# A change to a kernel

A Trainium2 kernel in raw Bass. Each change is traced through the code before it is run; then its result is given, and at the end why.

## The inputs

From the reference program:

~~~python
D_MODEL = 1024
BATCH = 1
SEQ = 1024
DEPTH = 1
DEC_BATCH = 8
DEC_SEQ = 8
PAST_LEN = 4096
PAGE_SIZE = 128
BRANCH_WIDTH = 512
N_BRANCH = 3
A_HEADS = 8
A_NOPE = 64
A_ROPE = 32
A_QK = A_NOPE + A_ROPE
A_VDIM = BRANCH_WIDTH // A_HEADS
KV_LORA = 256
Q_LORA = 384
ROPE_BASE = 10000.0
Q_BLOCK = 128
B_HEADS = 8
B_EXPAND = 128
B_VDIM = BRANCH_WIDTH // B_HEADS
B_FDIM = B_HEADS * B_EXPAND
HGRN_CHUNK = 32
N_MEM = 256
C_HEADS = 4
C_HDIM = BRANCH_WIDTH // C_HEADS
EPS = 1e-6
SPLITS = (Q_LORA, KV_LORA, A_ROPE, BRANCH_WIDTH, B_FDIM, B_FDIM, BRANCH_WIDTH, BRANCH_WIDTH,
          BRANCH_WIDTH, BRANCH_WIDTH, N_BRANCH * D_MODEL)
D_IN = sum(SPLITS)
kernel_name = "hybrid_mla_hgrn2_memxattn_gated_step"
_drawn_inputs = setup_inputs
def setup_inputs(seed: int = 0) -> dict:
    key = jax.random.key(seed)
    ks = jax.random.split(key, 24)
    f32 = jnp.float32
    n_pages = PAST_LEN // PAGE_SIZE
    n_used = DEC_BATCH * n_pages
    n_phys = n_used + n_used // 4
    def nrm(k, shape, sc):
        return jax.random.normal(k, shape, f32) * sc
    def gain(k, shape):
        return 1.0 + 0.1 * jax.random.normal(k, shape, f32)
    page_table = jax.random.permutation(ks[5], n_phys)[:n_used].reshape(DEC_BATCH, n_pages).astype(jnp.int32)
    return {
        "x_prompt": nrm(ks[0], (BATCH, SEQ, D_MODEL), 1.0),
        "x_sample": nrm(ks[1], (DEC_BATCH, DEC_SEQ, D_MODEL), 1.0),
        "mem_prompt": nrm(ks[2], (BATCH, N_MEM, D_MODEL), 1.0),
        "cache_kv_latent": nrm(ks[3], (DEPTH, n_phys, PAGE_SIZE, KV_LORA), 1.0),
        "cache_k_rope": nrm(ks[4], (DEPTH, n_phys, PAGE_SIZE, A_ROPE), 1.0),
        "page_table": page_table,
        "state_hgrn": nrm(ks[6], (DEPTH, DEC_BATCH, B_HEADS, B_EXPAND, B_VDIM), 0.5),
        "cache_mem_k": nrm(ks[7], (DEPTH, DEC_BATCH, N_MEM, C_HEADS, C_HDIM), 1.0),
        "cache_mem_v": nrm(ks[8], (DEPTH, DEC_BATCH, N_MEM, C_HEADS, C_HDIM), 1.0),
        "g_norm": gain(ks[9], (DEPTH, D_MODEL)),
        "w_in": nrm(ks[10], (DEPTH, D_MODEL, D_IN), D_MODEL ** -0.5),
        "g_q_lora": gain(ks[11], (DEPTH, Q_LORA)),
        "w_uq": nrm(ks[12], (DEPTH, Q_LORA, A_HEADS, A_QK), Q_LORA ** -0.5),
        "g_kv_lora": gain(ks[13], (DEPTH, KV_LORA)),
        "w_uk": nrm(ks[14], (DEPTH, KV_LORA, A_HEADS, A_NOPE), KV_LORA ** -0.5),
        "w_uv": nrm(ks[15], (DEPTH, KV_LORA, A_HEADS, A_VDIM), KV_LORA ** -0.5),
        "lb_logits": nrm(ks[16], (DEPTH + 1, B_FDIM), 1.0),
        "g_hgrn_out": gain(ks[17], (DEPTH, B_VDIM)),
        "g_mem_norm": gain(ks[18], (DEPTH, D_MODEL)),
        "w_mem_kv": nrm(ks[19], (DEPTH, D_MODEL, 2 * BRANCH_WIDTH), D_MODEL ** -0.5),
        "w_branch": nrm(ks[20], (DEPTH, N_BRANCH, BRANCH_WIDTH, D_MODEL), BRANCH_WIDTH ** -0.5),
        "w_out": nrm(ks[21], (DEPTH, D_MODEL, D_MODEL), D_MODEL ** -0.5),
        "g_final": gain(ks[22], (D_MODEL,)),
    }
def setup_inputs(seed=0):
    import zlib
    import numpy as np
    out = dict(_drawn_inputs(seed))
    spreads = {}
    factors = {'cache_kv_latent': 6.839,
     'cache_k_rope': 8.0,
     'g_q_lora': 8.0,
     'cache_mem_k': 5.263,
     'cache_mem_v': 4.138}
    for name, (base, spread) in spreads.items():
        noise = np.random.default_rng([zlib.crc32(name.encode()), seed]).standard_normal(out[name].shape)
        drawn = base * np.exp(spread * noise) if base else spread * noise
        out[name] = __import__('jax').numpy.asarray(drawn.astype(out[name].dtype))
    for name, factor in factors.items():
        out[name] = (out[name] * factor).astype(out[name].dtype)
    return out
~~~

## The kernel

This version passes the check below. Parts that the changes do not touch are left out, as marked.

~~~python
from contextlib import ExitStack
import concourse.bass as bass
from concourse import mybir
F32 = mybir.dt.float32
F32R = mybir.dt.float32r
I32 = mybir.dt.int32
BF16 = mybir.dt.bfloat16
ALU = mybir.AluOpType
ACT = mybir.ActivationFunctionType
AX = mybir.AxisListType
D = 1024
DC = D // 128
TP = 1024
NB, NS = 8, 8
TN = NB * NS
T = TP + TN
TILES = TP // 128
# ... lines 18 to 22 left out
HB, VB = 8, 64
# ... lines 24 to 28 left out
C_F, C_QB, C_I, C_ZB, C_QC, C_ZC, C_G = 1184, 2208, 3232, 3744, 4256, 4768, 5280
# ... lines 30 to 34 left out
    def __init__(self, eng, sem, base=0):
        self.eng, self.sem, self.base, self.n = eng, sem, base, 0
# ... lines 37 to 40 left out
def build(nc, x_prompt, x_sample, mem_prompt, lat_pool, rope_pool, page_table, state_in, mem_k, mem_v,
# ... lines 42 to 45 left out
    with ctx:
        WORDS = 53200
        with nc.sbuf_tensor("sb", [128, WORDS], F32) as sb:
# ... lines 49 to 58 left out
        def sem(name):
            sems.append(nc.alloc_semaphore(name))
            return sems[-1]
# ... lines 62 to 85 left out
        gate = keep.take(3 * 4, T)
# ... lines 87 to 140 left out
        tiles += [(x_sample.rearrange("b t d -> (b t) d"), TN, hT, TP, gn)]
# ... lines 142 to 288 left out
        def masked(high, x):
            return nc.vector.tensor_scalar(high.bitcast(I32), x.bitcast(I32), -4096, None, ALU.bitwise_and)
        def flat(w):
            return w.rearrange("p c e -> p (c e)")
# ... lines 293 to 303 left out
        s_z = [sem(f"gate_slab_loaded{i}") for i in range(3)]
# ... lines 305 to 314 left out
        with nc.Block() as block:
            @block.sync
            def _(sp):
                def first_gate(n):
                    sp.dma_start(gateRaw, w_cols[:, :, C_ZA + 128 * n:C_ZA + 128 * n + 128]).then_inc(s_z[n], 16)
# ... lines 320 to 342 left out
            def _(act):
# ... lines 344 to 347 left out
                def high_part(c):
                    act.wait_ge(s_hl, c + 1)
                    n = T if c < DC else DC * 128
                    nc.scalar.copy(highStageR[c % 2][:, 0:n], highStage[c % 2][:, 0:n]).then_inc(s_hh, 1)
# ... lines 352 to 355 left out
                for n, (dst, _, _) in enumerate(chunk_dst):
# ... lines 357 to 361 left out
                    for x, src in zip(token_pieces(dst), spans(4 * (n % 2), rows, r0)):
                        ins = nc.scalar.copy(x, src)
# ... lines 364 to 369 left out
                def memory(n):
                    act.wait_ge(s_mkv, n + 1)
                    nc.scalar.copy((mkNat if n < 2 else mvNat)[:, n % 2, :], bank(3 + 4 * (n % 2))).then_inc(s_mkv_ev, 1)
# ... lines 373 to 377 left out
                for i in range(1, TILES, 2):
                    act.wait_ge(s_nt, i + 1)
                    nc.scalar.copy(natural[i], bank(4 + i % 4, n=KVL + ROPE)).then_inc(s_nt_ev[1], 1)
            @block.vector
            def _(dve):
                chain = Chain(dve, s_v2)
                for c in range(DC):
                    if c >= 2:
                        dve.wait_ge(s_hd[c % 2], 32 * (c // 2))
                    masked(highStage[c % 2], hT[:, c, :]).then_inc(s_hm, 1)
                    dve.wait_ge(s_hm, c + 1)
                    nc.vector.tensor_tensor(lowStageR[c % 2], hT[:, c, :], highStage[c % 2], ALU.subtract).then_inc(s_hl, 1)
                for n in range(2):
                    dve.wait_ge(s_hd[n], 32 * DC // 2)
                    dve.wait_ge(s_z[n], 16)
                    high, low = highStage[n][:, 0:DC * 128], lowStageR[n][:, 0:DC * 128]
                    masked(high, flat(gateRaw)).then_inc(s_hm, 1)
                    dve.wait_ge(s_hm, DC + n + 1)
                    nc.vector.tensor_tensor(low, flat(gateRaw), high, ALU.subtract).then_inc(s_hl, 1)
# ... lines 397 to 416 left out
                chain.link(nc.vector.tensor_copy(ckvNewT, ckvT[:, :, TP:T]))
                nc.vector.tensor_copy(kpeNewT[0:32, :], kT[64:96, TP:T]).then_inc(s_kpe, 1)
# ... lines 419 to 484 left out
        oT = work.take(4, TP)
# ... lines 486 to 499 left out
        kT3 = [kT] + [work.take(TP) for _ in range(3)]
# ... lines 501 to 557 left out
        ITEMS4 = 16
        work = Arena(after_mem, after_attn_in)
        hHigh_at = work.at
        hLowR = [rounded(f"h_low{c}", c * T, 1, T)[:, 0, :] for c in range(DC)]
        hHighR = [rounded(f"h_high{c}", hHigh_at + c * T, 1, T)[:, 0, :] for c in range(DC)]
        high4_at = [after_prob, after_prob + DC * 128, after_oNat + DC * 128]
        low4_at = [after_hm - 2 * DC * 128, after_hm - DC * 128, after_oNat]
        zLow = [Arena(at, WORDS).take(DC, 128) for at in low4_at]
        zLowR = [rounded(f"gate_weights_low{i}", at, DC, 128) for i, at in enumerate(low4_at)]
        zHigh = [Arena(at, WORDS).take(DC, 128) for at in high4_at]
        zHighR = [rounded(f"gate_weights_high{i}", at, DC, 128) for i, at in enumerate(high4_at)]
        second_high_at = gate_at + 4 * T
        secondHighR = rounded("second_gate_weights_high", second_high_at, DC, 128)
        qc_at = WORDS - HC * T
        qcT = Arena(qc_at, WORDS).take(HC, T)
# ... lines 573 to 579 stand in the diff
        s_ze = sem("gate_evacuated")
        LAST_PAIR = STEPS3 * (PAIRS3 - 1)
        with nc.Block() as block:
            @block.sync
            def _(sp):
                for i in range(TILES + 1):
                    rows = 128 if i < TILES else TN
                    sp.wait_ge(s_nt_ev[i % 2], i // 2 + 1)
                    if i < TILES:
                        lat, pe_ = lat_p[0, 0, 128 * i:128 * i + 128, :], rope_p[0, 0, 128 * i:128 * i + 128, :]
                    else:
                        lat, pe_ = (a[0].rearrange("b t c -> (b t) c") for a in (lat_s, rope_s))
                    sp.dma_start(lat, natural[i][0:rows, 0:KVL]).then_inc(s_st, 16)
                    sp.dma_start(pe_, natural[i][0:rows, KVL:KVL + ROPE]).then_inc(s_st, 16)
                for c in range(DC):
                    sp.dma_start(hLowR[c].bitcast(F32), lD[:, c, :]).then_inc(s_hr, 16)
                for n in range(2):
                    sp.dma_start(flat(zLowR[n]).bitcast(F32), zD[1][:, n, :]).then_inc(s_hr, 16)
# ... lines 598 to 605 left out
                for n in range(2):
                    sp.dma_start(flat((zHighR[0], secondHighR)[n]).bitcast(F32), zD[0][:, n, :]).then_inc(s_hr, 16)
# ... lines 608 to 617 left out
            def _(act):
                def unit(m, v):
# ... lines 620 to 626 left out
                    elif u == U_QL:
                        act.wait_ge(s_u, UNITS * n + u + 1)
                        nc.scalar.copy(qLat[:, :, :, n, :],
                                       bank(b, n=128).rearrange("p (c b t) -> p c b t", c=2, b=NB)).then_inc(s_ua, 1)
                def low(g):
                    k = min(tile_of(g) + 1, 4) * 128
                    act.wait_ge(s_pt, g + 1)
                    nc.scalar.copy(probT[g % 4][:, 0:k], bank(4, n=k)).then_inc(s_pa, 1)
# ... lines 635 to 638 left out
                for j in range(TILES):
                    act.wait_ge(s_v, j + 1)
                    nc.scalar.copy(vAll[:, j, :], bank(V_BANK[j % 4])).then_inc(s_v_ev, 1)
# ... lines 642 to 661 left out
            def _(dve):
# ... lines 663 to 684 left out
                def rope_keep(n):
                    dve.wait_ge(s_qrot, n + 1)
                    src = qT3[n % 4][64:96, TP:T].rearrange("p (b t) -> p b t", b=NB)
# ... lines 688 to 700 left out
                def out(i):
                    m, j = i // TILES, TILES - 1 - i % TILES
                    dve.wait_ge(s_o, i + 1)
                    nc.vector.tensor_copy(oT[:, m, 128 * j:128 * j + 128], bank(6 + i % 2, n=128)).then_inc(s_oe, 1)
                dve.wait_ge(s_rot, 64)
                nc.vector.tensor_scalar(sinT[96:112, :], sinT[96:112, :], -1.0, None, ALU.mult).then_inc(s_sg3, 1)
                for copy3 in kT3[1:]:
                    nc.vector.tensor_copy(copy3[64:96, 0:TP], kT[64:96, 0:TP]).then_inc(s_kr3, 1)
# ... lines 709 to 744 left out
            def _(pe):
                def unit(m, v):
# ... lines 747 to 769 left out
                    else:
                        wait_unit_out(pe, n, U_WT)
                        wait_unit_out(pe, n, U_Q[-1])
                        for c in range(2):
                            mm = nc.tensor.matmul(bank(b, at=TN * c, n=TN), wkT_h[0:NOPE, c, :],
                                                  qT3[n % 4][0:NOPE, TP:T], start=True, stop=True,
                                                  skip_group_check=True)
                    mm.then_inc(s_u, 1)
                def scores(g):
# ... lines 779 to 787 left out
                    slot = 2 * (g % 2)
                    for b in range(2):
# ... lines 790 to 793 left out
                        mm = nc.tensor.matmul(bank(slot + b, n=cols), q[0:QK, 128 * j:128 * j + 128],
                                              k[0:QK, 512 * b:512 * b + cols], start=True, stop=diag >= 512)
                        if diag < 512:
                            mm = nc.tensor.matmul(bank(slot + b, at=diag, n=128), identB, causalB,
# ... lines 798 to 863 left out
        out4 = [gate[:, n, :] for n in range(8)] + [qcT[:, h, :] for h in range(HC)] + [gate[:, n, :] for n in range(8, 12)]
        def gate_weights(eng, n):
            c0 = first4[n // 4] + 128 * (n % 4)
            eng.dma_start(zLow[n % 3], w_cols[:, :, c0:c0 + 128]).then_inc(s_z[n % 3], 16)
        with nc.Block() as block:
            @block.sync
            def _(sp):
                for n in range(2, ITEMS4):
                    if n >= 3:
                        sp.wait_ge(s_zc, n - 2)
                    gate_weights(sp, n)
                sp.wait_ge(s_hf, 1)
                for b in range(R4):
# ... lines 877 to 897 stand in the diff
                    weights(n)
# ... lines 899 to 906 stand in the diff
                    act.wait_ge(s_zc, n + 1)
                    for x, src in zip(token_pieces(out4[n]), spans(4 * (n % 2))):
                        if 8 <= n < 12:
                            ins = nc.scalar.activation(x, src, ACT.Copy, scale=SCALE_C)
                        else:
                            ins = nc.scalar.activation(x, src, ACT.Silu)
                    ins.then_inc(s_ze, 1)
            @block.tensor
# ... lines 915 to 922 stand in the diff
                        w_high, w_low = secondHighR if n == 1 else zHighR[n % 3], zLowR[n % 3]
                        for part, (w, x) in enumerate(((w_high, high), (w_high, low), (w_low, high))):
                            for s, (t0, tn) in enumerate(TOKEN_SPANS):
                                mm = nc.tensor.matmul(bank(4 * (n % 2) + s, n=tn), w[:, c, :], x[:, t0:t0 + tn],
                                                      start=c == 0 and part == 0, stop=c == DC - 1 and part == 2)
                        if n == ITEMS4 - 1 and c == KEYS_OVER - 1:
                            mm.then_inc(s_hf, 1)
                    mm.then_inc(s_zc, 1)
        work = Arena(base, WORDS)
        LSLOTS = 6
        HS = HA * NS
        G = 8
        PAIRS = NB // 2
# ... lines 936 to 982 left out
        def gather(pool, j):
            p, g, slot = j // G, j % G, j % LSLOTS
            for a in range(2):
                rows = rows_of_page[:, G * (2 * p + a) + g:G * (2 * p + a) + g + 1]
                pool.indirect_dma_start(out=lat[slot][:, a, :], out_offset=None, in_=lat_rows,
                                        in_offset=bass.IndirectOffsetOnAxis(ap=rows, axis=0)).then_inc(s_kv[slot], 16)
                pool.indirect_dma_start(out=rop[slot][:, a, :], out_offset=None, in_=rope_rows,
                                        in_offset=bass.IndirectOffsetOnAxis(ap=rows, axis=0)).then_inc(s_kv[slot], 16)
        work = Arena(after_attn_in, qc_at)
        pc = work.take(3, M)
        pcT = work.take(2, 2, TP)
# ... lines 994 to 1029 left out
        def at_step(q, place):
            return {"maximum": 12, "exponentials": 13, "turn": 14, "turned": 15, "attend": 16, "normalise": 18,
                    "output": 19, "gate": 20}[place] + 12 * q
# ... lines 1033 to 1036 left out
        with nc.Block() as block:
# ... lines 1038 to 1051 left out
            def _(act):
                def turned(n):
# ... lines 1054 to 1057 left out
                    nc.scalar.copy(pcT[:, h % 2, :, 128 * j:128 * j + 128],
                                   bank(4, n=256).rearrange("p (c q) -> p c q", c=2)).then_inc(s_cte, 1)
                def keys(u):
# ... lines 1061 to 1064 left out
                    nc.scalar.copy(dst, bank(5)).then_inc(s_kte, 1)
# ... lines 1066 to 1093 left out
            def _(dve):
# ... lines 1095 to 1101 left out
                def gated(h):
                    dve.wait_ge(s_co, h + 1)
                    g = gate[:, 8 + h, 0:TP]
                    nc.vector.tensor_tensor(g, ps[:, 0:TP], g, ALU.mult).then_inc(s_cg, 1)
                def new_tokens(n, q):
# ... lines 1107 to 1122 left out
                    elif n == at_step(q, "gate"):
                        dve.wait_ge(s_nf, q + 1)
                        for h in range(HC):
                            g = gate[:, 8 + h, TP + 32 * q:TP + 32 * q + 32].rearrange("p (r t) -> p r t", r=R4)
                            o = bank(7 - q).rearrange("p (h r g t) -> p h r g t", h=HC, r=R4, g=HC)[:, h, :, h, :]
                            nc.vector.tensor_tensor(g, o, g, ALU.mult)
                for n in range(NQ):
# ... lines 1130 to 1133 left out
                    if n == 0:
                        dve.wait_ge(s_qx0, 1)
                        for hx in range(HC):
                            nc.vector.tensor_copy(qx[:, hx, :, NS * hx:NS * hx + NS],
                                                  qcT[:, hx, TP:T].rearrange("p (b t) -> p b t", b=NB)).then_inc(s_qx, 1)
# ... lines 1139 to 1273 left out
        with nc.Block() as block:
            @block.sync
            def _(sp):
# ... lines 1277 to 1282 left out
                sp.dma_start(spill[:, 4:8, :], gate[:, 8:12, :]).then_inc(s_spill, 16)
                sp.dma_start(spill[:, 0:4, 0:TP], gate[:, 0:4, 0:TP]).then_inc(s_spill, 16)
# ... lines 1285 to 1289 left out
                sp.dma_start(spill[:, 0:4, TP:T], aNew).then_inc(s_spill, 16)
# ... lines 1291 to 1306 left out
            def _(act):
                for k in range(STEPS + 1):
                    if k - 1 in FIRST_SPLITS:
                        i = FIRST_SPLITS.index(k - 1)
                        act.wait_ge(s_il0, i + 1)
                        nc.scalar.copy(vHighR[i], vHigh[i]).then_inc(s_ih0, 1)
# ... lines 1313 to 1326 left out
                    if k + 1 < STEPS and not is_new(k + 1):
                        j = group_of(k + 1)
                        for c in range(2):
                            act.wait_ge(s_t, 5 * j + c + 1)
                            nc.scalar.copy(latT[:, 0, c, :], bank(c)).then_inc(s_la, 1)
                        act.wait_ge(s_t, 5 * j + 5)
                        nc.scalar.copy(ropT.rearrange("p a t -> p (a t)"), bank(0, n=256)).then_inc(s_la, 1)
            @block.vector
            def _(dve):
# ... lines 1336 to 1385 left out
                nc.vector.tensor_copy(aNew, gate[:, 0:4, TP:T]).then_inc(s_an, 1)
                for k in range(STEPS + 2):
                    if k in FIRST_SPLITS:
# ... lines 1389 to 1391 left out
                        masked(vHigh[i], v).then_inc(s_im0, 1)
                        dve.wait_ge(s_im0, i + 1)
                        nc.vector.tensor_tensor(vLowR[i], v, vHigh[i], ALU.subtract).then_inc(s_il0, 1)
# ... lines 1395 to 1422 left out
            def _(pe):
                def turn(k):
                    j = group_of(k)
                    slot = j % LSLOTS
                    pe.wait_ge(s_kv[slot], 64 * (j // LSLOTS) + 64)
                    for a in range(2):
                        for c in range(2):
                            for i in range(4):
                                mm = nc.tensor.transpose(bank(2 * a + c, at=128 * i, n=128),
                                                         lat[slot][:, a, KVL * i + 128 * c:KVL * i + 128 * c + 128], ident)
                            mm.then_inc(s_t, 1)
                    pe.wait_ge(s_la, 3 * j + 1)
                    for a in range(2):
                        mm = nc.tensor.transpose(bank(0, at=128 * a, n=128), rop[slot][:, a, :], ident)
# ... lines 1437 to 1476 left out
                def attend(k):
# ... lines 1478 to 1485 left out
                    else:
                        slot = group_of(k) % LSLOTS
                        for i in range(4):
                            for a in range(2):
                                mm = nc.tensor.matmul(bank(7, HS, n=KVL, r0=HS * a), pt[:, i, HS * a:HS * a + HS],
                                                      lat[slot][:, a, KVL * i:KVL * i + KVL], start=i == 0, stop=i == 3,
# ... lines 1492 to 1553 left out
        vN = nc.dram_tensor("values", [TP, BW], F32, kind="Internal").ap()
# ... lines 1555 to 1568 left out
        with nc.Block() as block:
            @block.sync
            def _(sp):
# ... lines 1572 to 1580 left out
                for a, c0 in enumerate((C_F, C_QB)):
                    sp.dma_start(wfq[:, a], w_cols[:, :, c0:c0 + 128]).then_inc(s_wfq[a], 16)
# ... lines 1583 to 1587 left out
            def _(act):
                for i in (2, 3):
                    act.wait_ge(s_il, i - 1)
                    nc.scalar.copy(vHighR[i], vHigh[i]).then_inc(s_ih, 1)
                act.wait_ge(s_lm, 2)
                nc.scalar.activation(lt[:, 1:3, :], lt[:, 1:3, :], ACT.Exp).then_inc(s_le, 1)
                for a in range(2):
                    act.wait_ge(s_qlw, a + 1)
                    nc.scalar.copy(flat(wfqHighR[a]), flat(wfqHigh[:, a])).then_inc(s_qh, 1)
                for i in range(TILES + 1):
                    rows = 128 if i < TILES else TN
                    act.wait_ge(s_vp, i + 1)
                    nc.scalar.copy(vB[0:rows, i, :], bank(i % 8, rows)).then_inc(s_ve, 1)
            @block.vector
            def _(dve):
                chain = Chain(dve, s_v7)
                for i in (2, 3):
                    masked(vHigh[i], vslab[:, 2 * i:2 * i + 2, :]).then_inc(s_im, 1)
                    dve.wait_ge(s_im, i - 1)
                    nc.vector.tensor_tensor(vLowR[i], vslab[:, 2 * i:2 * i + 2, :], vHigh[i], ALU.subtract).then_inc(s_il, 1)
# ... lines 1608 to 1618 left out
                for a in range(2):
                    nc.vector.tensor_tensor(lt[:, 1 + a, :], lg[:, a, :], lt[:, 0, :], ALU.subtract).then_inc(s_lm, 1)
# ... lines 1621 to 1626 left out
                chain.link(nc.vector.tensor_tensor(lbv, lt[:, 4, :], lt[:, 1, :], ALU.subtract))
                nc.vector.tensor_scalar(lbc, lbv, -1.0, 1.0, ALU.mult, ALU.add).then_inc(s_v7, 1)
                for a in range(2):
                    dve.wait_ge(s_wfq[a], 16)
                    masked(flat(wfqHigh[:, a]), flat(wfq[:, a])).then_inc(s_qm, 1)
                    dve.wait_ge(s_qm, a + 1)
                    nc.vector.tensor_tensor(flat(wfqLowR[a]), flat(wfq[:, a]), flat(wfqHigh[:, a]), ALU.subtract)\
# ... lines 1634 to 1659 left out
        prod = [None] + [work.take((T if lv <= 3 else TP) >> lv) for lv in range(1, 8)]
# ... lines 1661 to 1671 left out
        ORDER = (1, 0, 2)
# ... lines 1673 to 1724 left out
        def tokens_of(lv):
            return T if lv <= 3 else TP
# ... lines 1727 to 1730 left out
        with nc.Block() as block:
            @block.sync
            def _(sp):
                def load_next(n, a):
                    if n < HB:
                        c0 = (C_F, C_QB)[a] + 128 * n
                    else:
                        c0 = C_G + D * ORDER[2 * (n - HB) + a]
                    sp.wait_ge(s_g, 2 * n - 1 + a)
                    sp.dma_start(wfq[:, a], w_cols[:, :, c0:c0 + 128]).then_inc(s_wfq[a], 16)
# ... lines 1741 to 1782 left out
            def _(act):
                def weights(n, a):
                    act.wait_ge(s_qlw, 2 * n + a + 1)
                    nc.scalar.copy(flat(wfqHighR[a]), flat(wfqHigh[:, a])).then_inc(s_qh, 1)
# ... lines 1787 to 1790 left out
                def gather_left(h, lv):
                    m = 1 << (lv - 1)
                    act.wait_ge(s_uk, 7 * h + lv - 1)
                    nc.scalar.copy(kL.rearrange("p (b r) -> p b r", r=m), pairs(kB[h % 2], m, TP)[:, :, 0, :]).then_inc(s_kl, 1)
                def keep_output(h):
# ... lines 1796 to 1799 left out
                    dst = oR[64 * hh:64 * hh + 64, 0:TP].rearrange("p (j a t) -> p a j t", a=2, t=128)
                    for a in range(2):
                        nc.scalar.copy(dst[:, a], bank(7, 64, r0=64 * a).rearrange("p (j t) -> p j t", t=128))\
                            .then_inc(s_oe8, 1)
                    nc.scalar.copy(oR[64 * hh:64 * hh + 64, TP:T], bank(6, 64, n=TN)).then_inc(s_oe8, 1)
# ... lines 1805 to 1812 left out
                for n in range(HB + 1):
# ... lines 1814 to 1823 left out
                    if runs:
                        weights(n, 1)
# ... lines 1826 to 1834 left out
                    if runs:
# ... lines 1836 to 1840 left out
                        for b in range(NB):
                            ins = nc.scalar.activation(sDec[:, b, :], s0[:, b, :], ACT.Copy,
                                                       scale=prod[3][:, (TP >> 3) + b:(TP >> 3) + b + 1])
# ... lines 1844 to 1846 left out
                        nc.scalar.copy(attC[:, 6].rearrange("p j t -> p (j t)"), bank(level_bank(7), n=256)).then_inc(s_c7, 1)
                        act.wait_ge(s_kn, n)
                        nc.scalar.copy(kN.rearrange("p j k -> p (j k)"), ps[:, 3 * 512:5 * 512]).then_inc(s_kne, 1)
                        nc.scalar.copy(kNs[0:TN, :], bank(5, TN, n=128)).then_inc(s_kne, 1)
                    weights(n + 1, 0)
# ... lines 1852 to 1856 left out
                for i in range(2):
                    act.wait_ge(s_fl, i + 1)
                    nc.scalar.copy(flat(firstHighR[i]), flat(firstHigh[:, i])).then_inc(s_fh, 1)
# ... lines 1860 to 1864 left out
            def _(dve):
# ... lines 1866 to 1876 left out
                def normalise(p):
                    dve.wait_ge(s_sp8, p + 1)
                    nc.vector.tensor_tensor(oR[:, 0:TP], oR[:, 0:TP], ps[:, 3 * 512:5 * 512], ALU.mult).then_inc(s_on8, 1)
                    nc.vector.tensor_tensor(oR[:, TP:T], oR[:, TP:T], bank(5, at=384, n=TN), ALU.mult).then_inc(s_on8, 1)
                def gated(p):
                    dve.wait_ge(s_on8, 2 * p + 2)
                    g = gate[:, 4 + p, :]
                    nc.vector.scalar_tensor_tensor(g, oR, gho, g, ALU.mult, ALU.mult).then_inc(s_og8, 1)
                def weights(n, a):
                    dve.wait_ge(s_wfq[a], 16 * n + 16)
                    masked(flat(wfqHigh[:, a]), flat(wfq[:, a])).then_inc(s_qm, 1)
                    dve.wait_ge(s_qm, 2 * n + a + 1)
                    nc.vector.tensor_tensor(flat(wfqLowR[a]), flat(wfq[:, a]), flat(wfqHigh[:, a]), ALU.subtract)\
                        .then_inc(s_qlw, 1)
                def first_weights():
                    dve.wait_ge(s_fw, 32)
                    dve.wait_ge(s_av, HB - 1)
                    for i in range(2):
                        masked(flat(firstHigh[:, i]), flat(firstLow[:, i])).then_inc(s_fm, 1)
                        dve.wait_ge(s_fm, i + 1)
                        nc.vector.tensor_tensor(flat(firstLowR[i]), flat(firstLow[:, i]), flat(firstHigh[:, i]), ALU.subtract)\
# ... lines 1898 to 1947 left out
                weights(1, 0)
                for n in range(1, HB + 1):
                    h, p = n - 1, norm_pair(n)
                    for lv in range(8):
# ... lines 1952 to 1960 left out
                        if lv == 1:
                            weights(n, 1)
# ... lines 1963 to 1966 left out
                        if lv == 6:
                            weights(n + 1, 0)
# ... lines 1969 to 1988 left out
            def _(pe):
# ... lines 1990 to 2004 left out
                def level(h, lv):
                    n = h + 1
                    q, k = qB[h % 2], kB[h % 2]
                    if lv == 0:
# ... lines 2009 to 2014 left out
                        nc.tensor.matmul(bank(5, TN, 256, TN), k[:, TP:T], q[:, TP:T], start=True, stop=True)
# ... lines 2016 to 2028 left out
                    if lv <= 3:
                        nc.tensor.matmul(bank(b, TN, 256, TN), k[:, TP:T], q[:, TP:T], start=True, stop=True)
# ... lines 2031 to 2076 left out
                def turn_keys(h):
# ... lines 2078 to 2081 left out
                    nc.tensor.transpose(bank(5, TN, n=128), k[:, TP:T], ident).then_inc(s_kn, 1)
# ... lines 2083 to 2090 left out
                def output(h):
# ... lines 2092 to 2096 left out
                    for b in range(NB):
                        nc.tensor.matmul(bank(6, VB, NS * b, NS), s0[:, b, :], q[:, TP + NS * b:TP + NS * b + NS],
# ... lines 2099 to 2146 left out
        ITEMS = 3 * DC
# ... lines 2148 to 2158 left out
        wLow = [Arena(at, WORDS).take(DC + 4, 128) for at in w_low_at]
        wHigh = [Arena(at, WORDS).take(DC + 4, 128) for at in w_high_at]
        wLowR = [rounded(f"weights_low{i}", at, DC + 4, 128) for i, at in enumerate(w_low_at)]
        wHighR = [rounded(f"weights_high{i}", at, DC + 4, 128) for i, at in enumerate(w_high_at)]
        lows = {0: [chunk_at[i] for i in (0, 1, 2, 3)], 2: [chunk_at[i] for i in (17, 18, 19, 8)]}
        highs = {1: [chunk_at[i] for i in (4, 5, 6, 7)], 2: [chunk_at[i] for i in (9, 10, 11, 12)],
                 0: [chunk_at[i] for i in (13, 14, 15, 16)]}
        raw = {br: [Arena(at, WORDS).take(HALF) for at in lows[br]] for br in lows}
        high = {br: [Arena(at, WORDS).take(HALF) for at in highs[br]] for br in highs}
        lowR = {br: [rounded(f"activations_low{br}{j}", at, 1, HALF)[:, 0, :] for j, at in enumerate(lows[br])] for br in lows}
        highR = {br: [rounded(f"activations_high{br}{j}", at, 1, HALF)[:, 0, :] for j, at in enumerate(highs[br])]
                 for br in highs}
        recLowR = [rounded(f"activations_low1{j}", gate_at + (4 + j) * T, 1, T)[:, 0, :] for j in range(4)]
        laterLow = [Arena(gate_at + (4 + 2 * i) * T, gate_end).take(4, 128) for i in range(2)]
        laterHigh = [Arena(gate_at + (5 + 2 * i) * T, gate_end).take(4, 128) for i in range(2)]
        laterLowR = [rounded(f"turn_weights_low{i}", gate_at + (4 + 2 * i) * T, 4, 128) for i in range(2)]
        laterHighR = [rounded(f"turn_weights_high{i}", gate_at + (5 + 2 * i) * T, 4, 128) for i in range(2)]
        s_wg = [sem(f"merge_weights_loaded{i}") for i in range(3)]
        s_wt = [sem(f"turn_weights_loaded{i}") for i in range(2)]
# ... lines 2178 to 2184 stand in the diff
        s_xm = sem("activation_high_masked")
        s_xl = sem("activation_low_ready")
        s_xh = sem("activation_split")
        s_gp = sem("merge_gate_projected")
        s_gs = sem("merge_gate_ready")
        s_bp = sem("branch_projected")
        s_bt = sem("branch_term")
        s_ba = sem("branch_summed")
        EARLY = 4
        early_low = [(2 * c + x) * T for c in range(EARLY) for x in range(2)]
        early_high = [gate_at + (i if i < 4 else i + 4) * T for i in range(2 * EARLY)]
        late_low = [chunk_at[0] + D * i for i in range(DC - EARLY)]
        late_high = [w_high_at[1] + D * i for i in range(3)] + [w_low_at[1]]
        wo = [[Arena(early_low[2 * c + x], WORDS).take(512) for x in range(2)] for c in range(EARLY)]
# ... lines 2199 to 2258 left out
        def split_index(k):
            return sum(in_slot(x) for x in range(k))
        def loads_of(k):
            return sum(1 if x == 2 else 2 for x in range(k + 1) if in_slot(x) and slot_of(x) == slot_of(k))
# ... lines 2263 to 2273 left out
        with nc.Block() as block:
            @block.sync
            def _(sp):
                def branch_rows(br, d):
                    return w_branch[0, br].rearrange("(c p) e -> p c e", p=128)[:, :, 128 * d:128 * d + 128]
                def load(k):
                    half, d, i = where(k)
                    br, slot = ORDER[i], slot_of(k)
                    before = [x for x in range(k) if in_slot(x) and slot_of(x) == slot]
                    if before:
                        sp.wait_ge(s_bp, before[-1] + 1)
                    if k > 2:
                        c0 = C_G + D * br + 128 * d
                        sp.dma_start(wLow[slot][:, 0:DC, :], w_cols[:, :, c0:c0 + 128]).then_inc(s_wg[slot], 16)
                    sp.dma_start(wLow[slot][:, DC:DC + 4, :], branch_rows(br, d)).then_inc(s_wg[slot], 16)
# ... lines 2289 to 2336 left out
                for n in range(4):
                    sp.wait_ge(s_yst[n], 16 * len(range(n, NTT, 4)))
            @block.vector
            def _(dve):
                def split(half, br):
                    if half:
                        dve.wait_ge(s_bp, ITEMS - 2 + ORDER.index(br))
                    for j in range(4):
                        n = chunk_index(half, br, j)
                        if br == 1:
                            x, low = gate[:, 4 + j, of_half(half)], recLowR[j][:, of_half(half)]
                        else:
                            dve.wait_ge(s_raw[br][j], 16 * half + 16)
                            x, low = raw[br][j], lowR[br][j]
# ... lines 2351 to 2365 stand in the diff
                        masked(flat(laterHigh[i]), flat(laterLow[i])).then_inc(s_tm, 1)
                        dve.wait_ge(s_tm, i + 1)
                        nc.vector.tensor_tensor(flat(laterLowR[i]), flat(laterLow[i]), flat(laterHigh[i]), ALU.subtract)\
                            .then_inc(s_tl, 1)
                def consume(k):
                    half, d, i = where(k)
                    dve.wait_ge(s_bp, k + 1)
                    if has_gate(k):
                        dve.wait_ge(s_gs, gates_through(k))
                    if i == 0:
                        out = yT[:, d, of_half(half)]
                    else:
                        out = term[:, i - 1, :]
                        if 16 * half + 2 * d + i - 2 > 0:
                            dve.wait_ge(s_ba, 16 * half + 2 * d + i - 2)
                    src = two(ps[:, 2048 * (k % 2) + 1024:2048 * (k % 2) + 2048])[:, :, 0:HS2]
                    nc.vector.tensor_tensor(two(out), src, two(gate_of(k)), ALU.mult).then_inc(s_bt, 1)
                def output_weights(p):
                    c, x = p // 2, p % 2
                    dve.wait_ge(s_wo[c][x], 16)
                    masked(woHigh[c][x], wo[c][x]).then_inc(s_om, 1)
                    dve.wait_ge(s_om, p + 1)
                    nc.vector.tensor_tensor(woLowR[c][x], wo[c][x], woHigh[c][x], ALU.subtract).then_inc(s_ol2, 1)
                def split_first():
                    dve.wait_ge(s_bp, ITEMS + 2)
                    dve.wait_ge(s_ba, 2 * DC)
                    for i in range(2):
                        y = yT[:, 4 * i:4 * i + 4, 0:128]
                        masked(y0High[i], y).then_inc(s_ym, 1)
                        dve.wait_ge(s_ym, i + 1)
                        nc.vector.tensor_tensor(y0LowR[i], y, y0High[i], ALU.subtract).then_inc(s_yl, 1)
                def split_y(i):
# ... lines 2398 to 2405 left out
                    r, n = tile_rows[i], (i - 1) % 2
                    y = yT[:, :, 128 * i:128 * i + r]
                    masked(yHigh[n][:, :, 0:r], y).then_inc(s_ym, 1)
                    dve.wait_ge(s_ym, i + 2)
                    nc.vector.tensor_tensor(yLowR[n][:, :, 0:r], y, yHigh[n][:, :, 0:r], ALU.subtract).then_inc(s_yl, 1)
                def finish(i):
                    r = tile_rows[i]
                    m = small[0:r, 16 + i:17 + i]
                    dve.wait_ge(s_sq11, i + 1)
                    nc.vector.tensor_scalar(m, small[0:r, i:i + 1], 1.0 / D, EPS, ALU.mult, ALU.add).then_inc(s_ms11, 1)
                    dve.wait_ge(s_rt11, i + 1)
                    nc.vector.reciprocal(m, m).then_inc(s_ri11, 1)
                    dve.wait_ge(s_ri11, i + 1)
# ... lines 2419 to 2445 stand in the diff
                        split_y(1)
# ... lines 2447 to 2454 stand in the diff
                        if p < 2 * EARLY:
                            output_weights(p)
                for p in range(2 * DC - 4, 2 * DC):
                    output_weights(p)
                split_y(2)
                dve.wait_ge(s_gf, 16)
                for i in range(NTT):
                    if i >= 1 and i + 2 < NTT:
                        split_y(i + 2)
                    r = tile_rows[i]
                    dve.wait_ge(s_xr[i % 2], 16 * (i // 2 + 1))
                    dve.wait_ge(s_y, i + 1)
                    if i >= 4:
                        dve.wait_ge(s_yst[i % 4], 16 * (i // 4))
                    nc.vector.tensor_tensor(res[i % 4][0:r], ps[0:r, 1024 * (i % 2):1024 * (i % 2) + D], xr[i % 2][0:r],
                                            ALU.add).then_inc(s_res, 1)
                    if i:
                        finish(i - 1)
                finish(NTT - 1)
            @block.gpsimd
# ... lines 2475 to 2481 stand in the diff
                    half, d, i = where(k)
                    if i == 0:
                        return
                    pool.wait_ge(s_bt, k + 1)
                    if 16 * half + 2 * d + i - 1 > 0:
                        pool.wait_ge(s_ba, 16 * half + 2 * d + i - 1)
                    y = yT[:, d, of_half(half)]
                    nc.gpsimd.tensor_tensor(y, y, term[:, i - 1, :], ALU.add).then_inc(s_ba, 1)
                add(1)
                pool.wait_ge(s_wl, 2)
                low(4)
                for k in range(2, ITEMS - 3):
                    add(k)
                    low(k + 3)
                low(ITEMS + 2)
                add(ITEMS - 2)
                low(ITEMS + 3)
                add(ITEMS - 1)
                low(ITEMS + 4)
                add(ITEMS + 1)
                for k in range(ITEMS + 2, 2 * ITEMS):
                    add(k)
                    if k + 3 < 2 * ITEMS:
                        low(k + 3)
            @block.scalar
            def _(act):
                def split(half, br):
                    for j in range(4):
                        act.wait_ge(s_xl, chunk_index(half, br, j) + 1)
# ... lines 2511 to 2518 stand in the diff
                        nc.scalar.copy(flat(laterHighR[i]), flat(laterHigh[i])).then_inc(s_th, 1)
                def gate_ready(k):
                    act.wait_ge(s_gp, gates_through(k))
                    if has_gate(k - 2):
                        act.wait_ge(s_bt, k - 1)
                    src = two(ps[:, 2048 * (k % 2):2048 * (k % 2) + 1024])[:, :, 0:HS2]
                    nc.scalar.activation(two(sg[k % 2]), src, ACT.Sigmoid).then_inc(s_gs, 1)
                def output_weights(p):
                    c, x = p // 2, p % 2
                    act.wait_ge(s_ol2, p + 1)
                    nc.scalar.copy(woHighR[c][x], woHigh[c][x]).then_inc(s_oh, 1)
                split(0, 1)
                prepare(2)
                split(0, 0)
                gate_ready(2)
                prepare(3)
                split(0, 2)
                gate_ready(3)
                prepare(4)
                for k in range(4, ITEMS):
                    if k + 1 < ITEMS:
                        prepare(k + 1)
# ... lines 2541 to 2544 left out
                prepare(ITEMS + 2)
                split(1, 0)
                prepare(ITEMS + 3)
                split(1, 2)
                prepare(ITEMS + 4)
                for k in range(ITEMS + 2, 2 * ITEMS):
                    if ITEMS + 4 < k + 1 < 2 * ITEMS:
                        prepare(k + 1)
                    gate_ready(k)
                    if k == ITEMS + 4:
                        for i in range(2):
                            act.wait_ge(s_yl, i + 1)
                            nc.scalar.copy(y0HighR[i], y0High[i]).then_inc(s_yh, 1)
# ... lines 2558 to 2560 left out
                def split_y(i):
                    r, n = tile_rows[i], (i - 1) % 2
                    act.wait_ge(s_yl, i + 2)
                    nc.scalar.copy(yHighR[n][:, :, 0:r], yHigh[n][:, :, 0:r]).then_inc(s_yh, 1)
# ... lines 2565 to 2569 left out
                split_y(2)
                for i in range(NTT):
                    if i >= 1 and i + 2 < NTT:
                        split_y(i + 2)
                    r = tile_rows[i]
                    act.wait_ge(s_res, i + 1)
                    if i:
                        act.wait_ge(s_sq11, i)
                    nc.scalar.activation(sqr[0:r, :], res[i % 4][0:r], ACT.Square, accum_out=small[0:r, i:i + 1])\
                        .then_inc(s_sq11, 1)
                    act.wait_ge(s_ms11, i + 1)
                    nc.scalar.activation(small[0:r, 16 + i:17 + i], small[0:r, 16 + i:17 + i], ACT.Sqrt).then_inc(s_rt11, 1)
            @block.tensor
            def _(pe):
# ... lines 2584 to 2590 stand in the diff
                    for c in range(DC):
                        for part, (w, x) in enumerate(((high8, hHigh8R[c]), (high8, hLowR[c]), (low, hHigh8R[c]))):
                            for s in range(2):
                                t0 = HALF * half + HS2 * s
                                mm = nc.tensor.matmul(bank(4 * (k % 2) + s, n=HS2), w[:, c, :], x[:, t0:t0 + HS2],
                                                      start=c == 0 and part == 0, stop=c == DC - 1 and part == 2)
                    mm.then_inc(s_gp, 1)
                def branch_product(k):
                    half, d, i = where(k)
                    br, slot = ORDER[i], slot_of(k)
# ... lines 2601 to 2607 stand in the diff
                    else:
                        low, high4 = firstLowR[i], firstHighR[i]
                    if k >= 2:
                        pe.wait_ge(s_bt, k - 1)
                    for c in range(4):
                        if d == 0:
                            pe.wait_ge(s_xh, chunk_index(half, br, c) + 1)
                        xl = recLowR[c][:, of_half(half)] if br == 1 else lowR[br][c]
                        xh = highR[br][c]
                        for part, (w, x) in enumerate(((high4, xh), (high4, xl), (low, xh))):
                            for s in range(2):
                                mm = nc.tensor.matmul(bank(4 * (k % 2) + 2 + s, n=HS2), w[:, c, :],
                                                      x[:, HS2 * s:HS2 * s + HS2],
                                                      start=c == 0 and part == 0, stop=c == 3 and part == 2)
# ... lines 2622 to 2663 left out
_OUTS = [(1, TP, D), (NB, NS, D), (1, 1, TP, KVL), (1, 1, TP, ROPE), (1, 1, HB, 128, VB),
         (1, 1, M, HC, EC), (1, 1, M, HC, EC), (1, NB, NS, KVL), (1, NB, NS, ROPE), (1, NB, HB, 128, VB)]
def constants():
# ... lines 2667 to 2670 left out
    pos = np.concatenate([np.arange(TP), np.tile(past + np.arange(NS), NB)]).astype(np.float32)
# ... lines 2672 to 2689 left out
    return {"c_ident": np.eye(128, dtype=np.float32), "c_ones": np.ones((128, 128), np.float32), "c_rot": swap,
# ... lines 2691 to 2694 left out
            "c_bmask": own.T.copy(), "c_vmask": own}
# ... lines 2696 to 2711 left out
~~~

## The check

Each version is built for the chip and then run in the instruction-level simulator with its race detector on. The run must end, and the outputs must be finite and agree with the reference within bounds. A version can fail by a data race, a semaphore race, a deadlock, NaN or inf, wrong values, a read of memory that it has not written, or a refusal by the build. The simulator fills memory that was never written with NaN and refuses most reads of bytes that still belong to an earlier tile.

## Change 1, to the kernel above

~~~diff
--- before.py
+++ after.py
@@ -573,7 +573,6 @@
         assert high4_at[1] + DC * 128 <= after_ahead <= qc_at
         SCALE_C = float(EC) ** -0.5
         s_hr = sem("h_parts_back")
-        s_zm = sem("gate_weight_high_masked")
         s_zl = sem("gate_weight_low_ready")
         s_zh = sem("gate_weight_split")
         s_zc = sem("gate_projected")
@@ -877,21 +876,13 @@
                     request_keys(sp, b)
             @block.vector
             def _(dve):
-                def weights(n):
-                    dve.wait_ge(s_z[n % 3], 16 * (n // 3 + 1))
-                    if n >= 3:
-                        dve.wait_ge(s_zc, n - 2)
-                    masked(flat(zHigh[n % 3]), flat(zLow[n % 3])).then_inc(s_zm, 1)
-                for n in range(2, ITEMS4):
-                    weights(n)
-                    if 6 <= n < 10:
-                        i = n - 6
-                        dve.wait_ge(s_ze, 4)
-                        nc.vector.tensor_tensor(gate[:, i, 0:TP], oT[:, i, :], gate[:, i, 0:TP], ALU.mult)
+                dve.wait_ge(s_ze, 4)
+                for i in range(4):
+                    nc.vector.tensor_tensor(gate[:, i, 0:TP], oT[:, i, :], gate[:, i, 0:TP], ALU.mult)
             @block.gpsimd
             def _(pool):
                 def weights(n):
-                    pool.wait_ge(s_zm, n - 1)
+                    pool.wait_ge(s_zh, n - 1)
                     nc.gpsimd.tensor_tensor(flat(zLowR[n % 3]), flat(zLow[n % 3]), flat(zHigh[n % 3]), ALU.subtract)\
                         .then_inc(s_zl, 1)
                 for n in range(2, ITEMS4):
@@ -899,8 +890,10 @@
             @block.scalar
             def _(act):
                 def weights(n):
-                    act.wait_ge(s_zl, n - 1)
-                    nc.scalar.copy(flat(zHighR[n % 3]), flat(zHigh[n % 3])).then_inc(s_zh, 1)
+                    act.wait_ge(s_z[n % 3], 16 * (n // 3 + 1))
+                    if n >= 3:
+                        act.wait_ge(s_zc, n - 2)
+                    nc.scalar.copy(flat(zHighR[n % 3]), flat(zLow[n % 3])).then_inc(s_zh, 1)
                 for n in range(ITEMS4):
                     if n + 2 < ITEMS4:
                         weights(n + 2)
@@ -915,8 +908,7 @@
             def _(pe):
                 for n in range(ITEMS4):
                     if n >= 2:
-                        pe.wait_ge(s_zh, n - 1)
-                    if n >= 2:
+                        pe.wait_ge(s_zl, n - 1)
                         pe.wait_ge(s_ze, n - 1)
                     for c in range(DC):
                         low, high = hLowR[c], hHighR[c]
@@ -2178,7 +2170,6 @@
         s_tm = sem("turn_weight_high_masked")
         s_tl = sem("turn_weight_low_ready")
         s_th = sem("turn_weight_split")
-        s_wm = sem("weight_high_masked")
         s_wl = sem("weight_low_ready")
         s_wh = sem("weight_split")
         s_raw = {br: [sem(f"branch_reloaded{br}{j}") for j in range(4)] for br in lows}
@@ -2351,15 +2342,12 @@
                         masked(high[br][j], x).then_inc(s_xm, 1)
                         dve.wait_ge(s_xm, n + 1)
                         nc.vector.tensor_tensor(low, x, high[br][j], ALU.subtract).then_inc(s_xl, 1)
-                def prepare(k, low_too=False):
+                def prepare(k):
                     slot, n = slot_of(k), split_index(k)
-                    dve.wait_ge(s_wg[slot], 16 * loads_of(k))
                     c0 = DC if k == 2 else 0
-                    masked(flat(wHigh[slot][:, c0:DC + 4]), flat(wLow[slot][:, c0:DC + 4])).then_inc(s_wm, 1)
-                    if low_too:
-                        dve.wait_ge(s_wm, n + 1)
-                        nc.vector.tensor_tensor(flat(wLowR[slot][:, c0:DC + 4]), flat(wLow[slot][:, c0:DC + 4]),
-                                                flat(wHigh[slot][:, c0:DC + 4]), ALU.subtract).then_inc(s_wl, 1)
+                    dve.wait_ge(s_wh, n + 1)
+                    nc.vector.tensor_tensor(flat(wLowR[slot][:, c0:DC + 4]), flat(wLow[slot][:, c0:DC + 4]),
+                                            flat(wHigh[slot][:, c0:DC + 4]), ALU.subtract).then_inc(s_wl, 1)
                 def turn_weights():
                     for i in range(2):
                         dve.wait_ge(s_wt[i], 16)
@@ -2419,27 +2407,21 @@
                     nc.vector.scalar_tensor_tensor(res[i % 4][0:r], res[i % 4][0:r], m, gfin[0:r, :], ALU.mult,
                                                    ALU.mult).then_inc(s_fin, 1)
                 split(0, 1)
-                prepare(2, True)
+                prepare(2)
                 split(0, 0)
                 consume(0)
-                prepare(3, True)
+                prepare(3)
                 consume(1)
                 split(0, 2)
-                prepare(4)
-                for k in range(2, ITEMS - 3):
+                for k in range(2, ITEMS - 2):
                     consume(k)
-                    prepare(k + 3)
-                consume(ITEMS - 3)
                 split(1, 1)
                 turn_weights()
-                prepare(ITEMS + 2)
                 consume(ITEMS - 2)
                 split(1, 0)
-                prepare(ITEMS + 3)
                 consume(ITEMS - 1)
                 split(1, 2)
                 consume(ITEMS)
-                prepare(ITEMS + 4)
                 consume(ITEMS + 1)
                 for k in range(ITEMS + 2, 2 * ITEMS):
                     if k == 2 * ITEMS - 1:
@@ -2447,8 +2429,6 @@
                         for p in range(2 * EARLY, 2 * DC - 4):
                             output_weights(p)
                     consume(k)
-                    if k + 3 < 2 * ITEMS:
-                        prepare(k + 3)
                     if k == ITEMS + 3:
                         split_first()
                     for p in pieces_at(k):
@@ -2475,7 +2455,7 @@
             def _(pool):
                 def low(k):
                     slot, n = slot_of(k), split_index(k)
-                    pool.wait_ge(s_wm, n + 1)
+                    pool.wait_ge(s_wh, n + 1)
                     nc.gpsimd.tensor_tensor(flat(wLowR[slot]), flat(wLow[slot]), flat(wHigh[slot]), ALU.subtract)\
                         .then_inc(s_wl, 1)
                 def add(k):
@@ -2511,8 +2491,8 @@
                         nc.scalar.copy(highR[br][j], high[br][j]).then_inc(s_xh, 1)
                 def prepare(k):
                     slot, c0 = slot_of(k), DC if k == 2 else 0
-                    act.wait_ge(s_wl, split_index(k) + 1)
-                    nc.scalar.copy(flat(wHighR[slot][:, c0:DC + 4]), flat(wHigh[slot][:, c0:DC + 4])).then_inc(s_wh, 1)
+                    act.wait_ge(s_wg[slot], 16 * loads_of(k))
+                    nc.scalar.copy(flat(wHighR[slot][:, c0:DC + 4]), flat(wLow[slot][:, c0:DC + 4])).then_inc(s_wh, 1)
                 def turn_weights():
                     for i in range(2):
                         act.wait_ge(s_tl, i + 1)
@@ -2584,7 +2564,7 @@
                 def gate_product(k):
                     half, slot = k // ITEMS, slot_of(k)
                     if k > 2:
-                        pe.wait_ge(s_wh, split_index(k) + 1)
+                        pe.wait_ge(s_wl, split_index(k) + 1)
                     if has_gate(k - 2):
                         pe.wait_ge(s_gs, gates_through(k - 2))
                     low, high8 = (wfqLowR[0], wfqHighR[0]) if k == 2 else (wLowR[slot], wHighR[slot])
@@ -2601,7 +2581,7 @@
                     if in_slot(k):
                         low, high4 = wLowR[slot][:, DC:DC + 4], wHighR[slot][:, DC:DC + 4]
                         if k == 2:
-                            pe.wait_ge(s_wh, 1)
+                            pe.wait_ge(s_wl, 1)
                     elif half:
                         low, high4 = laterLowR[i], laterHighR[i]
                         pe.wait_ge(s_th, i + 1)
~~~

### Trace

1. The hunks, in the diff's order.
- 573: semaphore `s_zm` goes.
- 877, vector: `weights(n)` and its mask go. The four products on `gate[:, i, 0:TP]` now follow one `s_ze >= 4`.
- 877, gpsimd: `weights(n)` waits on `s_zh` instead of `s_zm`.
- 899, scalar: `weights(n)` waits on `s_z`, and on `s_zc` for n >= 3, then copies raw `zLow` to `zHighR`.
- 915, tensor: waits on `s_zl` instead of `s_zh`.
- 2178: `s_wm` goes.
- 2351, vector `prepare`: waits on `s_wh`, then writes only the low part.
- 2419 and 2447: the vector keeps `prepare(2)` and `prepare(3)` only. The consume loop becomes `range(2, ITEMS - 2)`.
- 2475: pool `low` waits on `s_wh`.
- 2511: scalar `prepare` waits on `s_wg` and copies `wLow` to `wHighR`.
- 2584 and 2601: tensor waits on `s_wl`.

2. Arithmetic. The old high part was `masked(...)` with -4096, which clears 12 bits and leaves 11 mantissa bits. The scalar copy then wrote it as F32R. The new high part is the F32R result of a copy from the raw weight. Does the subtraction see the same value as the matmul? `zHigh` and `zHighR` both start at `high4_at`, and `wHigh` and `wHighR` both start at `w_high_at`, so it reads the bytes just written. If writing F32R rounds, high is the rounded weight and low = x - high is the small remainder, possibly negative. The three products high·high, high·low and low·high then remain accurate. If the write left the bytes raw, low would be 0 and the second-order correction would vanish. The Trainium skill's DMA page says a float32r destination always casts. That concerns DMA; it does not state the scalar engine's rounding. The cast reading fits the names `rounded` and the required F32R destinations. This remains a residual numeric risk.

3. Gate weights, n = 2: slot 2. Scalar iteration 0 calls `weights(2)`, waits `s_z[2] >= 16`, copies, and `s_zh` = 1. Pool waits `s_zh >= 1`, overwrites `zLow[2]` in place as `zLowR[2]`, and `s_zl` = 1. Tensor item 2 waits `s_zl >= 1`. Its read of `zHighR[2]` is ordered through pool's wait on `s_zh`. The scalar read of `zLow[2]` precedes pool's overwrite by the same semaphore. Closed.

4. n = 3: slot 0, `s_z[0] >= 32`, counting the 16 from the earlier slab load. The scalar waits `s_zc >= 1`, so item 0 has finished reading `zHighR[0]`. Middle trip n = 8: slot 2, `s_z[2] >= 48`, `s_zc >= 6`; item 5 was the last user of slot 2. Pool's read of `zHigh[2]` for item 5 came before `s_zl`, then tensor, then `s_zc`. Last, n = 15: slot 0, `s_z[0] >= 96`, `s_zc >= 13`, item 12 done. Every write after a read is ordered.

5. Can the scalar queue block itself? Iteration n calls `weights(n + 2)`, which needs `s_zc >= n`, that is item n-1 finished. Item n-1 needs `s_ze >= n - 2`, given by iterations up to n-3, and the low part of weights(n-1), whose high part came at iteration n-3. Both are earlier. The load of n+2 also needs `s_zc >= n`. No cycle.

6. Vector products: `s_ze >= 4` means `out4[0..3]`, gate chunks 0 to 3, are evacuated. Later evacuations write chunks 4 upward, `qcT` and chunks 8 to 11, while `secondHighR` lies at chunk 4. Nothing shown writes chunks 0 to 3 again in this block. `oT` is read earlier than before, which cannot expose it to an added overwrite. Closed.

7. Merge weights, start. Vector does `split(0, 1)`; scalar does its `split(0, 1)` and `prepare(2)`, with `s_wh` = 1. Vector `prepare(2)` waits 1 and reads `wHigh[slot][:, DC:DC + 4]`, exactly the copied range, with c0 = DC on both sides. `s_wl` = 1 frees the k = 2 branch product.

8. Vector `prepare(3)` now waits `s_wh >= 2` before `consume(1)`. The scalar reaches `prepare(3)` after `split(0, 0)` and `gate_ready(2)`, the latter needing the gate product of 2. Is that a cycle? The tensor issue order is left out. In the old code the scalar already ran `gate_ready(2)` before `split(0, 2)`, and the branch product of 2 waits for those `s_xh` values, so the gate product of 2 must precede it. Items 0 and 1 need splits (0,1) and (0,0), both already done, and no `s_bt`. The gate product of 2 does not wait on `s_wl`. So `s_wh` reaches 2, then `consume(1)` and `split(0, 2)` follow. Closed.

9. `s_wl` has two producers. Vector gives 1 and 2; pool does `pool.wait_ge(s_wl, 2)` before `low(4)`. Pool's increments are ordered after vector's, so each tensor threshold has one meaning. Closed.

10. Slot reuse. The old mask followed a `consume` on vector; the scalar copy now waits only for `s_wg`. `load(k)` begins with `sp.wait_ge(s_bp, before[-1] + 1)`, so a complete load implies the tensor engine finished the slot's previous branch product. `16 * loads_of(k)` counts every load of that slot, and the next one cannot start until this item is done; no partial mix can meet it. Pool's older read of `wHigh` precedes `s_wl`, the tensor product and then `s_bp`. Ordered. First use of slots depends on `w_high_at`, whose lines are left out.

11. Middle trip k = 10 on scalar: `prepare(11)` needs an earlier slot user finished, then `gate_ready(10)`. Pool `low(11)` follows `add(8)`, which needs `s_bt >= 9`; that depends on the branch product and gate of item 8, both before gate product 11. No cycle.

12. Half boundary, ITEMS = 24. Vector: `range(2, 22)` consumes through 21, the same as the old loop plus `consume(ITEMS - 3)`. Then `split(1, 1)` waits `s_bp >= 22`. Scalar `prepare(26)` is followed by `split(1, 0)`, `prepare(27)`, `split(1, 2)` and `prepare(28)`. Pool `low(26)` before `add(22)` needs `s_wh` for 26, which does not need `add(22)`. `consume(22)` needs `s_ba >= 13` and `consume(23)` needs 14; adds through 20 give 14. `consume(25)` needs 15, given by `add(22)`. Progress holds. The last `low(47)` follows `add(44)`, and 47 is the last item.

13. Late overlay: `late_high` uses `w_high_at[1]`. Vector writes the first of those output weights at k = 47, after `consume(46)`. The slot formula is left out, but scalar's slot write reaches tensor through pool's `s_wl`, then vector through `s_bp`. Removing the vector mask opens no unordered pair here.

14. Operands: the scalar copy takes an fp32 SBUF input and writes an F32R SBUF output, as it did before with another source. Vector and pool keep their subtraction operands. No space changes.

15. Weighing: every removed wait has a substitute on the shown lines. The riskiest new access is scalar's write of `wHighR[slot]` without a `consume` before it; `sp.wait_ge(s_bp, before[-1] + 1)` ahead of the load closes it. What remains is the rounding assumption of step 2 and the hidden first-use addresses. The forecast is a pass.

Verdict before the run: it passes the check (chance of passing: 83 in 100).

### Result

The version read memory that it had not written, or went out of bounds.

~~~text
RuntimeError: Attempt to read data for sbuf tensor sb (id: 6) accessed memory that's potentially conflicting with
  - gate_weights_high2 (line 55, 
~~~

## Trying a fix

The message, cut after "(line 55,", names a read through `sb` (id 6) of bytes that belong to `gate_weights_high2`. That tensor is `zHighR[2]`, at `high4_at[2]`. The changed scalar `weights(2)` writes it directly from `zLow[2]`. Pool then waits on `s_zh` and subtracts `flat(zHigh[n % 3])`, an `sb` view of the same bytes that nothing writes any more. The semaphore orders the pair, but the simulator refuses the view. The old order masked `zHigh` through `sb`, subtracted, and only then wrote `zHighR`. Removing the mask while keeping the `zHigh` operand set the fault off. A repair must read the rounded high part through its owner, as float32. The vector `prepare` and pool `low` make the same slip with `wHigh`. Changing these three operands keeps the mask-free plan.

~~~diff
--- before.py
+++ after.py
@@ -884,5 +884,5 @@
                 def weights(n):
                     pool.wait_ge(s_zh, n - 1)
-                    nc.gpsimd.tensor_tensor(flat(zLowR[n % 3]), flat(zLow[n % 3]), flat(zHigh[n % 3]), ALU.subtract)\
+                    nc.gpsimd.tensor_tensor(flat(zLowR[n % 3]), flat(zLow[n % 3]), flat(zHighR[n % 3]).bitcast(F32), ALU.subtract)\
                         .then_inc(s_zl, 1)
                 for n in range(2, ITEMS4):
@@ -2348,5 +2348,5 @@
                     dve.wait_ge(s_wh, n + 1)
                     nc.vector.tensor_tensor(flat(wLowR[slot][:, c0:DC + 4]), flat(wLow[slot][:, c0:DC + 4]),
-                                            flat(wHigh[slot][:, c0:DC + 4]), ALU.subtract).then_inc(s_wl, 1)
+                                            flat(wHighR[slot][:, c0:DC + 4]).bitcast(F32), ALU.subtract).then_inc(s_wl, 1)
                 def turn_weights():
                     for i in range(2):
@@ -2457,5 +2457,5 @@
                     slot, n = slot_of(k), split_index(k)
                     pool.wait_ge(s_wh, n + 1)
-                    nc.gpsimd.tensor_tensor(flat(wLowR[slot]), flat(wLow[slot]), flat(wHigh[slot]), ALU.subtract)\
+                    nc.gpsimd.tensor_tensor(flat(wLowR[slot]), flat(wLow[slot]), flat(wHighR[slot]).bitcast(F32), ALU.subtract)\
                         .then_inc(s_wl, 1)
                 def add(k):
~~~

Each subtraction now reads the tensor that the scalar copy wrote, after the same `s_zh` or `s_wh` wait, so no read crosses from `sb` into a rounded tensor. `bitcast(F32)` after `flat` already stands in the DMA lines, and addresses, shapes and counts stay the same. The new risk is numeric: the low part depends on the F32R copy storing a rounded value. Left-out first uses of the merge slots could still hide an order fault. A pass remains likely. Chance of passing: 86 in 100.

The patched version passed the check.

The run confirms that the reported read and the two `wHighR` reads now pass the check, and that the values stay within bounds; no hunk was run alone, and no chip was used. The patch only quiets the check: addresses, waits and stored values are unchanged. It gives up no overlap and no part of the change. "A repair must read the rounded high part through its owner" is too strong: a restored `masked(flat(zHigh[n % 3]), ...)` ahead of the read, with the scalar copy to `zHighR` after the subtraction again, would also do, at the price of undoing the change. The body of `rounded` is left out; that it makes a tensor apart from `sb` is read from the message, which names `gate_weights_high2` beside `sb`.

## Why change 1 failed

The stated check decides the case: it refuses most reads of bytes that still belong to another tensor, even where both tensors share the address and the read is well ordered. The passing kernel was protected by `masked(flat(zHigh[n % 3]), ...)`: pool read `zHigh` after that write, and scalar wrote `zHighR` only after `s_zl`.

On a chip both names are one address, and `pool.wait_ge(s_zh, n - 1)` orders the read after the write. By the code only the checker objects; a chip was not run.

The trace in hindsight. Step 2 went wrong. It noted that `zHigh` and `zHighR` both start at `high4_at` and concluded "so it reads the bytes just written". Equal addresses were taken as sufficient, though the check tracks which tensor owns the bytes. The printed lines gave a hint: `zHigh` is `Arena(at, WORDS).take(DC, 128)`, while `zHighR` is `rounded(f"gate_weights_high{i}", at, DC, 128)`, and the diff deletes the only printed write of `zHigh` in that block.

Step 14 repeated the slip with "Vector and pool keep their subtraction operands": the operands were kept but their writer was not. Step 7 has the same error for `wHigh` against `wHighR`, where it checked the column range and the semaphore but not the name. The "Closed" of step 3 holds for the order alone: it follows the very item, n = 2, whose pool read was refused. Step 15 is false where it says that only the rounding and the hidden first-use addresses remain.

The rounding doubt left open in step 2 did not stop the patched version, which subtracts the value stored by the scalar copy and agrees with the reference within bounds. The slot and semaphore counts of steps 3 to 5 recount correctly.

To carry over. When a change deletes the write to one of two overlapping tensors and leaves a read through that tensor, find the last write of those bytes before the read and see that it goes through the same tensor, under whichever view of it; a shared address and a correct semaphore do not satisfy this checker.
